# A change to a kernel

A Trainium2 kernel in Tile for eight cores. Each change is traced through the code before it is run; then its result is given, and at the end why.

## The reference

~~~python
import jax, jax.numpy as jnp
from jax import lax
import numpy as np
D_MODEL = 2048
BATCH = 1
SEQ = 2048
DEPTH = 1
D_MIX = D_MODEL
W_POOL = D_MIX // 2
W_LRU = D_MIX - W_POOL
POOL_WINDOWS = (2, 4, 8, 16)
N_POOL_GROUPS = len(POOL_WINDOWS)
POOL_GROUP = W_POOL // N_POOL_GROUPS
N_LRU_HEADS = 4
LRU_HEAD = W_LRU // N_LRU_HEADS
N_DIR = 2
CONV_WIDTH = 4
LRU_C = 8.0
EPS = 1e-6
kernel_name = "bidir_hybrid_pool_rglru_block"
def rms_norm(x, g):
    xf = x.astype(jnp.float32)
    y = xf * lax.rsqrt(jnp.mean(xf * xf, axis=-1, keepdims=True) + EPS)
    return (y * g.astype(jnp.float32)).astype(x.dtype)
def pool_mixer(u, w_pool, b_pool, pool_scale):
    B, S, _ = u.shape
    uf = u.astype(jnp.float32)
    cs = jnp.concatenate([jnp.zeros((B, 1, W_POOL), jnp.float32), jnp.cumsum(uf, axis=1)], axis=1)
    t = jnp.arange(S)
    outs = []
    for g, w in enumerate(POOL_WINDOWS):
        lo = w // 2
        hi = w - lo - 1
        start = jnp.maximum(t - lo, 0)
        end = jnp.minimum(t + hi, S - 1) + 1
        csg = cs[..., g * POOL_GROUP:(g + 1) * POOL_GROUP]
        total = csg[:, end, :] - csg[:, start, :]
        cnt = (end - start).astype(jnp.float32)[None, :, None]
        outs.append(total / cnt - uf[..., g * POOL_GROUP:(g + 1) * POOL_GROUP])
    pooled = jnp.stack(outs, axis=2).astype(u.dtype)
    mixed = jnp.einsum('bsgp,gpq->bsgq', pooled, w_pool) + b_pool
    return mixed.reshape(B, S, W_POOL) * pool_scale
def centred_dwconv(u, conv_w, conv_b):
    S = u.shape[1]
    left = CONV_WIDTH // 2
    up = jnp.pad(u, ((0, 0), (left, CONV_WIDTH - left - 1), (0, 0)))
    out = conv_b
    for k in range(CONV_WIDTH):
        out = out + up[:, k:k + S, :] * conv_w[k]
    return out
def linear_scan(a, b, reverse):
    def combine(l, r):
        a_l, b_l = l
        a_r, b_r = r
        return a_l * a_r, a_r * b_l + b_r
    _, h = lax.associative_scan(combine, (a, b), axis=1, reverse=reverse)
    return h
def bidir_rg_lru(u, w_gate, b_gate, lru_lambda):
    B, S, _ = u.shape
    uh = u.reshape(B, S, N_LRU_HEADS, LRU_HEAD)
    gates = jnp.einsum('bshc,nhce->nbshe', uh, w_gate) + b_gate[:, None, None]
    gates = jax.nn.sigmoid(gates.astype(jnp.float32))
    r = gates[..., :LRU_HEAD].reshape(N_DIR, B, S, W_LRU)
    i = gates[..., LRU_HEAD:].reshape(N_DIR, B, S, W_LRU)
    log_a = -LRU_C * r * jax.nn.softplus(-lru_lambda.astype(jnp.float32))[:, None, None, :]
    a = jnp.exp(log_a)
    mult = jnp.sqrt(-jnp.expm1(2.0 * log_a))
    bx = mult * i * u.astype(jnp.float32)[None]
    h_f = linear_scan(a[0], bx[0], reverse=False)
    h_b = linear_scan(a[1], bx[1], reverse=True)
    return (h_f + h_b).astype(u.dtype)
def setup_float32(seed: int = 0) -> dict:
    key = jax.random.key(0)
    ks = jax.random.split(key, 24)
    f32 = jnp.float32
    nrm = lambda k, shape, s: jax.random.normal(k, shape, f32) * s
    a0 = jax.random.uniform(ks[14], (DEPTH, N_DIR, W_LRU), f32, 0.9, 0.999)
    p = a0 ** (1.0 / LRU_C)
    lru_lambda = jnp.log(p) - jnp.log1p(-p)
    return {
        "x": nrm(ks[0], (BATCH, SEQ, D_MODEL), 1.0),
        "c": nrm(ks[1], (BATCH, D_MODEL), 1.0),
        "norm_g": 1.0 + nrm(ks[2], (DEPTH, D_MODEL), 0.02),
        "w_ada": nrm(ks[3], (DEPTH, D_MODEL, 3 * D_MODEL), 0.5 * D_MODEL ** -0.5),
        "b_ada": nrm(ks[4], (DEPTH, 3 * D_MODEL), 0.02),
        "w_in": nrm(ks[5], (DEPTH, D_MODEL, 2 * D_MIX), D_MODEL ** -0.5),
        "b_in": nrm(ks[6], (DEPTH, 2 * D_MIX), 0.02),
        "w_pool": nrm(ks[7], (DEPTH, N_POOL_GROUPS, POOL_GROUP, POOL_GROUP), POOL_GROUP ** -0.5),
        "b_pool": nrm(ks[8], (DEPTH, N_POOL_GROUPS, POOL_GROUP), 0.02),
        "pool_scale": 1.0 + nrm(ks[9], (DEPTH, W_POOL), 0.1),
        "conv_w": nrm(ks[10], (DEPTH, CONV_WIDTH, W_LRU), CONV_WIDTH ** -0.5),
        "conv_b": nrm(ks[11], (DEPTH, W_LRU), 0.02),
        "w_gate": nrm(ks[12], (DEPTH, N_DIR, N_LRU_HEADS, LRU_HEAD, 2 * LRU_HEAD), LRU_HEAD ** -0.5),
        "b_gate": nrm(ks[13], (DEPTH, N_DIR, N_LRU_HEADS, 2 * LRU_HEAD), 0.02),
        "lru_lambda": lru_lambda,
        "out_norm_pool_g": 1.0 + nrm(ks[15], (DEPTH, W_POOL), 0.02),
        "out_norm_lru_g": 1.0 + nrm(ks[16], (DEPTH, W_LRU), 0.02),
        "w_out": nrm(ks[17], (DEPTH, D_MIX, D_MODEL), D_MIX ** -0.5),
        "b_out": nrm(ks[18], (DEPTH, D_MODEL), 0.02),
        "final_norm_g": 1.0 + nrm(ks[19], (D_MODEL,), 0.02),
    }
def reference_float32(x, c, norm_g, w_ada, b_ada, w_in, b_in, w_pool, b_pool, pool_scale,
              conv_w, conv_b, w_gate, b_gate, lru_lambda, out_norm_pool_g, out_norm_lru_g,
              w_out, b_out, final_norm_g):
    c_act = jax.nn.silu(c)
    for l in range(DEPTH):
        mod = c_act @ w_ada[l] + b_ada[l]
        shift, scale, gate = jnp.split(mod, 3, axis=-1)
        h = rms_norm(x, norm_g[l]) * (1.0 + scale[:, None, :]) + shift[:, None, :]
        z = h @ w_in[l] + b_in[l]
        u_pool = z[..., :W_POOL]
        u_lru = z[..., W_POOL:D_MIX]
        g_pool = z[..., D_MIX:D_MIX + W_POOL]
        g_lru = z[..., D_MIX + W_POOL:]
        y_pool = pool_mixer(u_pool, w_pool[l], b_pool[l], pool_scale[l])
        y_lru = bidir_rg_lru(centred_dwconv(u_lru, conv_w[l], conv_b[l]),
                             w_gate[l], b_gate[l], lru_lambda[l])
        y_pool = rms_norm(y_pool, out_norm_pool_g[l]) * jax.nn.silu(g_pool)
        y_lru = rms_norm(y_lru, out_norm_lru_g[l]) * jax.nn.silu(g_lru)
        y = jnp.concatenate([y_pool, y_lru], axis=-1) @ w_out[l] + b_out[l]
        x = x + gate[:, None, :] * y
    return rms_norm(x, final_norm_g)
_first_inputs = setup_float32
def setup_float32(seed=0):
    import zlib
    import numpy as np
    out = dict(_first_inputs(seed))
    spreads = {}
    factors = {'norm_g': 8.0,
     'b_ada': 3.384,
     'b_in': 5.438,
     'b_pool': 30.42,
     'pool_scale': 4.119,
     'conv_b': 6.436,
     'b_gate': 27.218,
     'out_norm_pool_g': 32.709,
     'out_norm_lru_g': 31.162,
     'b_out': 64.0,
     'final_norm_g': 8.544}
    for name, (base, spread) in spreads.items():
        noise = np.random.default_rng([zlib.crc32(name.encode()), seed]).standard_normal(out[name].shape)
        drawn = base * np.exp(spread * noise) if base else spread * noise
        out[name] = __import__('jax').numpy.asarray(drawn.astype(out[name].dtype))
    for name, factor in factors.items():
        out[name] = (out[name] * factor).astype(out[name].dtype)
    return out
_narrow_inputs = setup_float32
def setup_float32(seed=0):
    out = dict(_narrow_inputs(seed))
    wider = {'out_norm_pool_g': 4.48, 'out_norm_lru_g': 4.48, 'b_out': 9.2, 'final_norm_g': 3.3}
    for name, times in wider.items():
        mean = out[name].mean()
        out[name] = (mean + times * (out[name] - mean)).astype(out[name].dtype)
    return out
_drawn_inputs = setup_float32
def setup_float32(seed=0):
    import zlib
    import numpy as np
    out = dict(_drawn_inputs(seed))
    spreads = {}
    factors = {}
    for name, (base, spread) in spreads.items():
        noise = np.random.default_rng([zlib.crc32(name.encode()), seed]).standard_normal(out[name].shape)
        drawn = base * np.exp(spread * noise) if base else spread * noise
        out[name] = __import__('jax').numpy.asarray(drawn.astype(out[name].dtype))
    for name, factor in factors.items():
        out[name] = (out[name] * factor).astype(out[name].dtype)
    return out
def setup_inputs():
    return {k: jnp.asarray(v).astype(jnp.bfloat16) for k, v in setup_float32(0).items()}
def reference(**inputs):
    out = reference_float32(**{k: v.astype(jnp.float32) for k, v in inputs.items()})
    return jax.tree.map(lambda v: v.astype(jnp.bfloat16), out)
~~~

## The kernel

This version passes the check below. Parts that the changes do not touch are left out, as marked.

~~~python
import numpy as np
import ml_dtypes
from concourse import mybir, bass
from concourse.replica_groups import get_dma_mask_from_physical, logical_to_physical_core_id
from concourse.libnrt import PhysicalAddress
Q = ("core_b", "hbm")
AF = mybir.ActivationFunctionType
ALU = mybir.AluOpType
AX = mybir.AxisListType
BF = mybir.dt.bfloat16
F32 = mybir.dt.float32
NB = 416
def input_shard_spec():
    return {
# ... lines 15 to 17 left out
        "conv_w": (None, None, Q),
        "conv_b": (None, Q),
# ... lines 20 to 23 left out
        "b_gate": (None, None, Q, None),
        "lru_lambda": (None, None, Q),
    }
def band_tables():
    S = 2048
    tab = np.zeros((8, 128, NB), np.float32)
    for pid in range(8):
# ... lines 31 to 33 left out
        def coef(s, t):
            a, b = max(t - lo, 0), min(t + hi, S - 1)
            v = 1.0 / (b - a + 1) if a <= s <= b else 0.0
            return v - (1.0 if s == t else 0.0)
        base = th * 1024
        for slot, j in ((0, 0), (1, 3), (2, 7)):
            for d in range(128):
                t = base + j * 128 + d
                for s in range(max(0, d - 16), min(128, d + 17)):
                    tab[pid, s, slot * 128 + d] = coef(base + j * 128 + s, t)
        for d in range(8):
            t = base + 3 * 128 + d
            for s in range(112, 128):
                tab[pid, s, 384 + d] = coef(base + 2 * 128 + s, t)
            t = base + 3 * 128 + 120 + d
            for s in range(16):
                tab[pid, s, 392 + d] = coef(base + 4 * 128 + s, t)
        if th == 1:
            for d in range(8):
                for s in range(8):
                    tab[pid, s, 400 + d] = coef(base - 8 + s, base + d)
        else:
            for d in range(8):
                for s in range(8):
                    tab[pid, 8 + s, 408 + d] = coef(base + 1024 + s, base + 1016 + d)
    return tab.astype(ml_dtypes.bfloat16)
def mask_tables():
    m = np.zeros((8, 128, 34), np.float32)
    for pid in range(8):
        th, q = pid // 4, pid % 4
        m[pid, :, 0] = 1.0 if th == 1 else 0.0
        m[pid, :, 1] = 1.0 if th == 0 else 0.0
        part = (1 - th) * 4 + q
        v = np.zeros((8, 4), np.float32)
        if th == 1:
            v[part, 0:2] = 1.0
        else:
            v[part, 2:4] = 1.0
        m[pid, :, 2:] = v.reshape(-1)[None, :]
    return m
def kernel(tc, ins, outs):
    nc = tc.nc
    V, A, P, T, S = nc.vector, nc.scalar, nc.gpsimd, nc.tensor, nc.sync
    G8 = [list(range(8))]
    out = outs[0]
    x, w_in, w_ada = ins["x"], ins["w_in"], ins["w_ada"]
    ident_d = nc.inline_tensor(np.eye(128, dtype=ml_dtypes.bfloat16), name="ident_d")
    band_d = nc.inline_tensor(band_tables(), name="band_d")
    mask_d = nc.inline_tensor(mask_tables(), name="mask_d")
    pS = S.partition_id()
    thS, qS = pS // 4, pS & 3
    pP = P.partition_id()
    qP = pP & 3
    with tc.sbuf_pool(name="main", bufs=1) as mp, tc.psum_pool(name="psum", bufs=8) as pp:
        used = [0]
        def at(name, shape, dt, off=None):
            n = int(np.prod(shape[1:])) * (4 if dt == F32 else 2)
            if off is None:
                off = used[0]
                used[0] = off + (n + 31) // 32 * 32
            return mp.tile(shape, dt, name=name, offset=off)
        def psum(shape=(128, 512), dt=F32):
            return pp.tile(list(shape), dt, name="ps", tag="ps")
# ... lines 97 to 103 stand in the diff
        xt = [at("x%d" % j, [128, 2048], BF) for j in range(8)]
        trs = [at("tr%d" % j, [128, 1024], F32, off=B0 + j * 4096) for j in range(2)]
        tis = [at("ti%d" % j, [128, 1024], BF, off=B0 + 8192 + j * 2048) for j in range(2)]
        a2s = [at("a2%d" % j, [128, 1024], BF, off=B0 + 12288 + j * 2048) for j in range(2)]
        tns = [at("tn%d" % j, [128, 1024], BF, off=B0 + 16384 + j * 2048) for j in range(2)]
        used[0] = B0
        YP = [at("YP%d" % h, [128, 4, 516], F32) for h in range(2)]
        YL = [at("YL%d" % h, [128, 4, 516], F32) for h in range(2)]
        C0 = used[0]
        wada_s = at("wada_s", [128, 16, 512], BF)
        wada_g = at("wada_g", [128, 16, 512], BF, off=C0)
        bx = at("bx", [128, 4, 1024], BF, off=C0)
        vv = at("vv", [128, 4, 1024], BF, off=C0 + 8192)
        hh = at("hh", [128, 4, 1024], BF, off=C0 + 8192)
        D0 = used[0]
        w_o = at("w_o", [128, 16, 512], BF)
        xs = [at("xs%d" % j, [128, 2048], BF, off=D0 + j * 4096) for j in range(2)]
        sqj = at("sqj", [128, 2048], BF, off=D0 + 8192)
        xh = at("xh", [16, 2048], BF, off=D0 + 12288)
        wgate = at("wgate", [128, 2, 2, 512], BF)
        wpool = at("wpool", [128, 2, 256], BF)
        ident = at("ident", [128, 128], BF)
# ... lines 126 to 137 stand in the diff
        MOD = at("MOD", [128, 8, 4], F32)
        gs = at("gs", [128, 16], F32)
        shc = at("shc", [128, 16], BF)
        car = at("car", [128, 4], F32)
        CAR = at("CAR", [128, 8, 4], F32)
        cm = at("cm", [128, 8, 4], F32)
        ci = at("ci", [128, 4], F32)
        hv = at("hv", [128, 48], F32)
        bU = at("bU", [128, 2], F32)
        bG = at("bG", [128, 4], F32)
        hG = at("hG", [128, 4], F32)
        kk = at("kk", [128, 24], F32)
        ssx = [at("ssx%d" % j, [128, 1], F32) for j in range(9)]
        rx = [at("rx%d" % j, [128, 1], F32) for j in range(9)]
        mh = at("mh", [128, 16], F32)
        rr = [at("rr%d" % j, [128, 4], F32) for j in range(4)]
        rq = [at("rq%d" % j, [128, 4], F32) for j in range(4)]
        gcol = at("gcol", [128, 4], F32)
        ghi = at("ghi", [128, 4], BF)
        glo = at("glo", [128, 4], F32)
        gate_bc = at("gate_bc", [128, 512], F32)
        gb_bc = at("gb_bc", [128, 512], F32)
        fg_bc = at("fg_bc", [128, 512], BF)
        bo_bc = at("bo_bc", [128, 512], BF)
        hTh = at("hTh", [128, 16, 16], BF)
        U0 = used[0]
        ulru = at("ulru", [128, 2, 1032], BF)
        uc = at("uc", [128, 2, 1024], BF)
        upool = at("upool", [128, 8, 256], BF)
        y2p = at("y2p", [128, 2, 1024], BF, off=used[0] - 4096)
        uhalo = at("uhalo", [16, 256], BF)
        uht = at("uht", [128, 2, 16], BF)
        pooled = at("pooled", [128, 2, 1024], BF)
        yl = at("yl", [128, 2, 1024], BF, off=used[0] - 4096)
        yp = at("yp", [128, 2, 1024], BF)
        y2l = at("y2l", [128, 2, 1024], BF, off=used[0] - 4096)
        payP = [at("payP%d" % h, [128, 516], F32) for h in range(2)]
        payL = [at("payL%d" % h, [128, 516], F32) for h in range(2)]
        zts = [at("zt%d" % h, [128, 512], BF) for h in range(3)]
        yzs = [at("yz%d" % h, [128, 512], BF) for h in range(3)]
        caccs = [at("cacc%d" % h, [128, 256], F32) for h in range(4)]
        dg = at("dg", [128, 8, 128], BF)
        O0 = U0
        t1s = [at("t1_%d" % i, [128, 512], F32, off=O0 + i * 2048) for i in range(2)]
        xbs = [at("xb_%d" % i, [128, 512], F32, off=O0 + 4096 + i * 2048) for i in range(2)]
        xos = [at("xo_%d" % i, [128, 512], BF, off=O0 + 8192 + i * 1024) for i in range(2)]
        pays = [at("po_%d" % i, [128, 257], F32, off=O0 + 8192 + 2048 + i * 1056) for i in range(2)]
# ... lines 185 to 211 stand in the diff
        def ld_win(dst, c0, off, halves=2):
            for h in range(halves):
                k = 16 // halves
                S.dma_start(
                    out=dst[:, h * k:(h + 1) * k, c0:c0 + 256],
                    in_=w_in[0, h * k * 128:(h + 1) * k * 128, bass.ds(qS * 256 + off, 256)].rearrange("(k p) n -> p k n", p=128),
                )
        def ld_x(j):
# ... lines 220 to 226 stand in the diff
        S.dma_start(out=xh[8:16, :], in_=x[0, bass.ds(thS * 1016 + 1024, 8), :])
        for j in range(4, 8):
# ... lines 229 to 235 stand in the diff
        V.memset(mh[:], -0.5)
# ... lines 237 to 255 stand in the diff
        def rstd(j, src, rows, dst):
            A.activation(sqj[0:rows, :], src, AF.Square, accum_out=ssx[j][0:rows, :])
            V.tensor_scalar(ssx[j][0:rows, :], ssx[j][0:rows, :], 1.0 / 2048, 1e-6, op0=ALU.mult, op1=ALU.add)
            P.tensor_tensor(rx[j][0:rows, :], ssx[j][0:rows, :], mh[0:rows, 0:1], op=ALU.pow)
            V.tensor_scalar(dst, src, rx[j][0:rows, :], None, op0=ALU.mult)
        def x_chunk(ch):
            for jj in range(2):
                rstd(ch * 2 + jj, xt[ch * 2 + jj][:], 128, xs[jj][:])
            for K4 in range(4):
                pt = psum((128, 4, 256), BF)
                for jj in range(2):
                    for k in range(4):
                        K = K4 * 4 + k
                        T.transpose(pt[:, k, jj * 128:(jj + 1) * 128], xs[jj][:, K * 128:(K + 1) * 128], ident[:])
                o = hT[:, K4 * 4:K4 * 4 + 4, ch * 256:(ch + 1) * 256]
                if K4 == 1:
                    A.activation(o, pt[:], AF.Copy)
                else:
                    V.tensor_copy(o, pt[:])
        def u_lru_cols(src, c0, n):
# ... lines 276 to 282 stand in the diff
            b = ch * 256 + 255 if ch < 3 else 1024
            for m in range(2):
                ca = caccs[(ch * 2 + m) % 4][:, 0:b - a] if b - a <= 256 else None
                if ca is None:
                    ca = cacc_l[:, 0:b - a]
                V.tensor_scalar(ca, ulru[:, m, a:b], hv[:, 12 + m:13 + m], hv[:, 10 + m:11 + m], op0=ALU.mult, op1=ALU.add)
                for k in range(1, 4):
# ... lines 290 to 313 stand in the diff
        V.tensor_tensor(kk[:, 4:8], lam, kk[:, 0:4], op=ALU.max)
        A.activation(kk[:, 8:12], kk[:, 4:8], AF.Exp, scale=-1.0)
        A.activation(kk[:, 8:12], kk[:, 8:12], AF.Ln, bias=1.0)
        V.tensor_scalar(kk[:, 0:4], kk[:, 0:4], 0.0, None, op0=ALU.max)
        V.tensor_tensor(kk[:, 8:12], kk[:, 8:12], kk[:, 0:4], op=ALU.add)
        V.tensor_scalar(kk[:, 12:16], kk[:, 8:12], -4.0, None, op0=ALU.mult)
        V.tensor_scalar(kk[:, 16:20], kk[:, 8:12], -8.0, None, op0=ALU.mult)
        V.tensor_scalar(kk[:, 20:24], kk[:, 8:12], 4.0, None, op0=ALU.mult)
        def scale_w(w, c0, n):
            for K4 in range(4):
                o = w[:, K4 * 4:K4 * 4 + 4, c0:c0 + n]
                P.tensor_tensor(o, o, gs[:, K4 * 4:K4 * 4 + 4].unsqueeze(2).to_broadcast([128, 4, n]), op=ALU.mult)
        for ch in range(4):
            pu = u_lru_cols(hT, ch * 256, 256)
            if ch < 3:
                x_chunk(ch + 1)
            for m in range(2):
                o = ulru[:, m, 2 + ch * 256: 2 + (ch + 1) * 256]
                if m == 0:
                    V.tensor_scalar(o, pu[:, 0:256], bU[:, 0:1], None, op0=ALU.add)
                else:
                    A.activation(o, pu[:, 256:512], AF.Identity, bias=bU[:, 1:2])
            if ch == 0:
                rstd(8, xh[:], 16, xh[:])
                ph = psum((128, 16, 16), BF)
                for K in range(16):
                    T.transpose(ph[:, K, :], xh[:, K * 128:(K + 1) * 128], ident[0:16, 0:16])
                V.tensor_copy(hTh[:], ph[:])
                pu = u_lru_cols(hTh, 0, 16)
# ... lines 343 to 349 stand in the diff
            for hf in range(2):
                pg = psum()
                for K in range(2):
                    T.matmul(pg[:], lhsT=wgate[:, d, K, e * 128:(e + 1) * 128], rhs=uc[:, K, hf * 512:(hf + 1) * 512], start=(K == 0), stop=(K == 1))
                res.append(pg)
            return res
        def u_pool(j):
# ... lines 357 to 363 stand in the diff
            tr, ti = trs[i % 2], tis[i % 2]
            pr = gate_mm(d, m)
            for hf in range(2):
                A.activation(tr[:, hf * 512:(hf + 1) * 512], pr[hf][:], AF.Tanh, bias=hv[:, 20 + d * 4 + m:21 + d * 4 + m])
            pi = gate_mm(d, 2 + m)
            for hf in range(2):
                A.activation(ti[:, hf * 512:(hf + 1) * 512], pi[hf][:], AF.Tanh, bias=hv[:, 20 + d * 4 + 2 + m:21 + d * 4 + 2 + m])
        def lru_elem(i):
            d, m = i // 2, i % 2
            tr, ti, a2, tn = trs[i % 2], tis[i % 2], a2s[i % 2], tns[i % 2]
            A.activation(a_all[:, i, :], tr[:], AF.Exp, bias=kk[:, 12 + i:13 + i], scale=kk[:, 12 + i:13 + i])
            A.activation(a2[:], tr[:], AF.Exp, bias=kk[:, 16 + i:17 + i], scale=kk[:, 16 + i:17 + i])
            A.activation(tn[:], tr[:], AF.Tanh, bias=kk[:, 20 + i:21 + i], scale=kk[:, 20 + i:21 + i])
            V.tensor_scalar(ti[:], ti[:], 1.0, None, op0=ALU.add)
            P.tensor_tensor(vv[:, i, :], ti[:], uc[:, m, :], op=ALU.mult)
            V.scalar_tensor_tensor(out=bx[:, i, :], in0=a2[:], scalar=1.0, in1=tn[:], op0=ALU.add, op1=ALU.mult)
        for h in range(2):
            S.dma_start(
                out=wada_g[:, h * 8:(h + 1) * 8, :],
                in_=w_ada[0, h * 1024:(h + 1) * 1024, bass.ds(qS * 512 + 4096, 512)].rearrange("(k p) n -> p k n", p=128),
            )
        P.dma_start(out=fg_bc[:], in_=ins["final_norm_g"][:].partition_broadcast(128))
        P.dma_start(out=bo_bc[:], in_=ins["b_out"][0].partition_broadcast(128))
        for h in range(2):
            S.dma_start(
# ... lines 389 to 410 stand in the diff
            V.tensor_scalar(dg[:, i, :], ident[:], gcol[:, i:i + 1], None, op0=ALU.mult)
            V.tensor_scalar(dg[:, 4 + i, :], ident[:], glo[:, i:i + 1], None, op0=ALU.mult)
        pgt = psum()
# ... lines 414 to 429 stand in the diff
                for jj in range(4):
                    j = hf * 4 + jj
                    c = jj * 128
                    slot = 0 if j == 0 else (2 if j == 7 else 1)
                    ms = slice(m * 128, (m + 1) * 128)
                    T.matmul(pb[:, c:c + 128], lhsT=upool[:, j, ms], rhs=band[:, slot * 128:(slot + 1) * 128], start=True, stop=False)
                    if j > 0:
                        T.matmul(pb[:, c:c + 8], lhsT=upool[:, j - 1, ms], rhs=band[:, 384:392], start=False, stop=False)
                    else:
                        T.matmul(pb[:, c:c + 8], lhsT=uhalo[:, ms], rhs=band[0:16, 400:408], start=False, stop=False)
                    if j < 7:
                        T.matmul(pb[:, c + 120:c + 128], lhsT=upool[:, j + 1, ms], rhs=band[:, 392:400], start=False, stop=True)
                    else:
                        T.matmul(pb[:, c + 120:c + 128], lhsT=uhalo[:, ms], rhs=band[0:16, 408:416], start=False, stop=True)
                A.activation(pooled[:, m, hf * 512:(hf + 1) * 512], pb[:], AF.Copy)
        for m in range(2):
            for hf in range(2):
                pq = psum()
                for K in range(2):
                    T.matmul(pq[:], lhsT=wpool[:, K, m * 128:(m + 1) * 128], rhs=pooled[:, K, hf * 512:(hf + 1) * 512], start=(K == 0), stop=(K == 1))
                V.tensor_scalar(yp[:, m, hf * 512:(hf + 1) * 512], pq[:], v2T[:, 6 + m:7 + m], v2T[:, 8 + m:9 + m], op0=ALU.add, op1=ALU.mult)
        zi = [0]
        def g_half(c0, g0, y, pay, hf):
            for m in range(2):
                pg = psum()
                for K in range(16):
                    T.matmul(pg[:], lhsT=w_g[:, K, c0 + m * 128:c0 + (m + 1) * 128], rhs=hT[:, K, hf * 512:(hf + 1) * 512], start=(K == 0), stop=(K == 15))
                zt, yz = zts[zi[0] % 3], yzs[zi[0] % 3]
                zi[0] += 1
                A.activation(zt[:], pg[:], AF.Tanh, bias=hG[:, g0 + m:g0 + m + 1], scale=0.5)
                V.scalar_tensor_tensor(out=yz[:], in0=pg[:], scalar=bG[:, g0 + m:g0 + m + 1], in1=y[:, m, hf * 512:(hf + 1) * 512], op0=ALU.add, op1=ALU.mult)
                V.scalar_tensor_tensor(out=pay[:, m * 256:(m + 1) * 256].bitcast(BF), in0=zt[:], scalar=1.0, in1=yz[:], op0=ALU.add, op1=ALU.mult)
        def sumsq(y2, pays):
            pss = psum()
            for j in range(8):
                for m in range(2):
                    T.matmul(pss[:, j:j + 1], lhsT=y2[:, m, j * 128:(j + 1) * 128], rhs=ones[:, 0:1], start=(m == 0), stop=(m == 1))
            for hf in range(2):
                V.tensor_copy(pays[hf][:, 512:516], pss[:, hf * 4:hf * 4 + 4])
        def arms(fn):
            for arm in tc.SwitchCoreId([mybir.EngineType.Pool], n=128):
                fn(arm)
        def target(arm, rank):
            base = arm.logical - arm.logical % 8
            dst = logical_to_physical_core_id(base + rank, arm.node_id_4, trn_type="TRN2")
            pa = PhysicalAddress.from_phys(dst, node_id=arm.node_id_4)
            return pa, get_dma_mask_from_physical(arm.pa.phys, dst), dst
        def count(arm, senders):
            base = arm.logical - arm.logical % 8
            tot = 0
            for s in senders:
                p = logical_to_physical_core_id(base + s, arm.node_id_4, trn_type="TRN2")
                tot += bin(get_dma_mask_from_physical(p, arm.pa.phys)).count("1")
            return tot
        with tc.collective(replica_groups=G8, shared_outs=[CAR[:]] + [t[:] for t in YP + YL], sems=5) as cc:
            sC = cc.sems[0]
            def gather(Y, pay, sem):
                def fn(arm):
                    r = arm.logical % 8
                    g0 = r - r % 4
                    for t in range(4):
                        pa, mk, _ = target(arm, g0 + t)
                        cc.remote_dma(Y[:, r % 4, :], pay[:], remote_sem=sem, pid=pa.pnc, routing_id=pa.rid, dma_engine_mask=mk)
                    cc.wait_inc(sem, count(arm, range(g0, g0 + 4)), acquire=[Y[:]])
                arms(fn)
            for i in range(4):
                A.activation(bx[:, i, :], bx[:, i, :], AF.Sqrt)
            for i in range(4):
                V.tensor_tensor(bx[:, i, :], bx[:, i, :], vv[:, i, :], op=ALU.mult)
            def scan(i, init):
# ... lines 500 to 502 left out
                V.tensor_tensor_scan(o, aa, bb, initial=init, op0=ALU.mult, op1=ALU.add)
# ... lines 504 to 507 left out
            n = cc.remote_dma_broadcast_einops(CAR[:], car[:], remote_sem=sC, repeat="R p f -> S p R f")
            cc.wait_inc(sC, n, acquire=[CAR[:]])
            for m in range(2):
                A.activation(y2p[:, m, :], yp[:, m, :], AF.Square)
# ... lines 512 to 517 left out
            P.tensor_tensor(gb_bc[:], gate_bc[:], bo_bc[:], op=ALU.mult)
            for K in range(16):
                V.tensor_scalar(w_o[:, K, :], w_o[:, K, :], hv[:, 32 + K:33 + K], None, op0=ALU.mult)
                P.tensor_tensor(w_o[:, K, :], w_o[:, K, :], gate_bc[:], op=ALU.mult)
            V.tensor_tensor(cm[:], CAR[:], mask[:, 2:34].rearrange("p (r f) -> p r f", f=4), op=ALU.mult)
            V.tensor_reduce(ci[:], cm[:].rearrange("p r f -> p f r"), axis=AX.X, op=ALU.add)
            for m in range(2):
                scan(m, ci[:, m:m + 1])
                scan(2 + m, ci[:, 2 + m:3 + m])
                V.tensor_tensor(yl[:, m, :], hh[:, m, :], hh[:, 2 + m, :], op=ALU.add)
                A.activation(y2l[:, m, :], yl[:, m, :], AF.Square)
            P.memset(big[:, 8192:12288], 0.0)
# ... lines 530 to 534 left out
        def rnorm(Y, i):
            V.tensor_reduce(rr[i][:], Y[:, :, 512:516].rearrange("p s j -> p j s"), axis=AX.X, op=ALU.add)
            V.tensor_scalar(rr[i][:], rr[i][:], 1.0 / 1024, 1e-6, op0=ALU.mult, op1=ALU.add)
            P.tensor_tensor(rq[i][:], rr[i][:], mh[:, 0:4], op=ALU.pow)
        def oproj(Y, j, k0):
            po = psum()
            jj = j % 4
            for K in range(8):
                T.matmul(po[:], lhsT=Y[j // 4][:, K // 2, (K % 2) * 256 + jj * 64:(K % 2) * 256 + (jj + 1) * 64].bitcast(BF), rhs=w_o[:, k0 + K, :], start=(K == 0), stop=(K == 7))
            return po
        with tc.collective(replica_groups=G8, shared_outs=[big[:]], sems=8) as cc:
            for h in range(2):
                rnorm(YP[h], h)
            pP = {}
            for j in range(4):
                pP[j] = oproj(YP, j, 0)
            for h in range(2):
                rnorm(YL[h], 2 + h)
            for j in range(8):
                pL = oproj(YL, j, 8)
                if j + 4 < 8:
                    pP[j + 4] = oproj(YP, j + 4, 0)
                b = j % 2
                S.dma_start(out=xos[b][:], in_=x[0, bass.ds(thS * 1024 + j * 128, 128), bass.ds(qS * 512, 512)])
                P.tensor_tensor(xbs[b][:], xos[b][:], gb_bc[:], op=ALU.add)
                V.scalar_tensor_tensor(out=t1s[b][:], in0=pP[j][:], scalar=rq[j // 4][:, j % 4:j % 4 + 1], in1=xbs[b][:], op0=ALU.mult, op1=ALU.add)
                V.scalar_tensor_tensor(out=t1s[b][:], in0=pL[:], scalar=rq[2 + j // 4][:, j % 4:j % 4 + 1], in1=t1s[b][:], op0=ALU.mult, op1=ALU.add)
                A.activation(sjunk[:], t1s[b][:], AF.Square, accum_out=pays[b][:, 256:257])
                V.tensor_tensor(pays[b][:, 0:256].bitcast(BF), t1s[b][:], fg_bc[:], op=ALU.mult)
# ... lines 564 to 570 left out
        for j in range(8):
            ft = fss[:, j * 2:j * 2 + 2]
            fr = fss[:, 16 + j * 2:18 + j * 2]
            V.tensor_reduce(ft, RECV[:, j, :, 256:257].rearrange("p (t s) o -> p t (s o)", s=4), axis=AX.X, op=ALU.add)
            V.tensor_scalar(ft, ft, 0.0, 1.0 / 2048, op0=ALU.max, op1=ALU.mult)
            V.tensor_scalar(ft, ft, 1e-6, None, op0=ALU.add)
            P.tensor_tensor(fr, ft, mh[:, 0:2], op=ALU.pow)
            for t in range(2):
                o = RECV[:, j, t * 4:(t + 1) * 4, 0:256].bitcast(BF)
                V.tensor_scalar(o, o, fr[:, t:t + 1], None, op0=ALU.mult)
                S.dma_start(out=out[0, t * 1024 + j * 128:t * 1024 + (j + 1) * 128, :].rearrange("p (s n) -> p s n", s=4), in_=o)
~~~

## The check

Each version is built for the chip and then run in the instruction-level simulator with its race detector on. The run must end, and the outputs must be finite and agree with the reference within bounds. A version can fail by a data race, a semaphore race, a deadlock, NaN or inf, wrong values, a read of memory that it has not written, or a refusal by the build. The simulator fills memory that was never written with NaN and refuses most reads of bytes that still belong to an earlier tile. Tile gives a tile its slot at its first write; tiles of one tag take their slots in the order in which the code first writes them, while other ready work may be reordered; a deadlock over slots is found when the kernel is built.

## Change 1, to the kernel above

~~~diff
--- before.py
+++ after.py
@@ -97,7 +97,8 @@
         big = at("big", [128, 16448], F32)
         RECV = big[:].rearrange("p (j r f) -> p j r f", j=8, r=8)
         hT = big[:, 0:8192].bitcast(BF).rearrange("p (k t) -> p k t", k=16)
-        w_u = big[:, 8192:12288].bitcast(BF).rearrange("p (k t) -> p k t", k=16)
+        w_ul = big[:, 8192:10240].bitcast(BF).rearrange("p (k t) -> p k t", k=16)
+        w_up = big[:, 10240:12288].bitcast(BF).rearrange("p (k t) -> p k t", k=16)
         w_g = big[:, 12288:16384].bitcast(BF).rearrange("p (k t) -> p k t", k=16)
         a_all = big[:, 8192:12288].rearrange("p (k t) -> p k t", k=4)
         B0 = used[0]
@@ -126,12 +127,10 @@
         ones = at("ones", [128, 128], BF)
         band = at("band", [128, NB], BF)
         mask = at("mask", [128, 34], F32)
-        c_row = at("c_row", [16, 128], BF)
-        V1 = at("V1", [24, 128], BF)
-        V2 = at("V2", [48, 128], BF)
-        cT = at("cT", [128, 16], F32)
-        v1T = at("v1T", [128, 24], F32)
-        v2T = at("v2T", [128, 48], F32)
+        V1 = at("V1", [80, 128], BF)
+        V2 = at("V2", [52, 128], BF)
+        v1T = at("v1T", [128, 80], F32)
+        v2T = at("v2T", [128, 52], F32)
         th_c = at("th_c", [128, 16], F32)
         cact = at("cact", [128, 16], BF)
         modl = at("modl", [128, 4], F32)
@@ -185,27 +184,21 @@
         sjunk = at("sjunk", [128, 512], BF, off=O0 + 8192 + 2048 + 2112)
         fss = at("fss", [128, 32], F32)
         print("SBUF used", used[0])
-        A.dma_start(out=c_row[:], in_=ins["c"][0].rearrange("(k p) -> k p", p=128))
+        rows = lambda ap: ap.rearrange("(k p) -> k p", p=128)
+        A.dma_start(out=V1[0:16, :], in_=rows(ins["c"][0]))
         A.dma_start(out=ident[:], in_=ident_d[:, :])
+        A.dma_start(out=V1[16:32, :], in_=rows(ins["norm_g"][0]))
+        A.dma_start(out=V1[32:80, :], in_=rows(ins["b_ada"][0]))
         for s in range(2):
             S.dma_start(
                 out=wada_s[:, :, s * 256:(s + 1) * 256],
                 in_=w_ada[0, :, bass.ds(pS * 256 + s * 2048, 256)].rearrange("(k p) n -> p k n", p=128),
             )
-        rows = lambda ap: ap.rearrange("(k p) -> k p", p=128)
-        P.dma_start(out=V1[16:18, :], in_=rows(ins["b_ada"][0, bass.ds(pP * 256, 256)]))
-        P.dma_start(out=V1[18:20, :], in_=rows(ins["b_ada"][0, bass.ds(pP * 256 + 2048, 256)]))
-        P.dma_start(out=V1[0:16, :], in_=rows(ins["norm_g"][0]))
-        P.dma_start(out=V1[20:24, :], in_=rows(ins["b_ada"][0, bass.ds(qP * 512 + 4096, 512)]))
-        for i in range(3):
-            P.dma_start(out=V2[2 * i:2 * i + 2, :], in_=rows(ins["b_in"][0, bass.ds(qP * 256 + 1024 * (i + 1), 256)]))
-        P.dma_start(out=V2[10:12, :], in_=rows(ins["conv_b"][0]))
-        P.dma_start(out=V2[12:20, :], in_=ins["conv_w"][0].rearrange("t (k p) -> (t k) p", p=128))
         P.dma_start(out=mask[:], in_=mask_d[bass.ds(pP, 1)].rearrange("o p n -> p (o n)"))
+        P.dma_start(out=V2[20:28, :], in_=ins["b_gate"][0, :, 0].rearrange("n (k p) -> (n k) p", p=128))
+        P.dma_start(out=V2[28:32, :], in_=ins["lru_lambda"][0].rearrange("n (k p) -> (n k) p", p=128))
         P.dma_start(out=V2[6:8, :], in_=rows(ins["b_pool"][0, 0]))
         P.dma_start(out=V2[8:10, :], in_=rows(ins["pool_scale"][0]))
-        P.dma_start(out=V2[20:28, :], in_=ins["b_gate"][0, :, 0].rearrange("n (k p) -> (n k) p", p=128))
-        P.dma_start(out=V2[28:32, :], in_=ins["lru_lambda"][0].rearrange("n (k p) -> (n k) p", p=128))
         P.dma_start(out=V2[32:40, :], in_=rows(ins["out_norm_pool_g"][0]))
         P.dma_start(out=V2[40:48, :], in_=rows(ins["out_norm_lru_g"][0]))
         P.dma_start(out=band[:], in_=band_d[bass.ds(pP, 1)].rearrange("o p n -> p (o n)"))
@@ -220,7 +213,12 @@
             S.dma_start(out=xt[j][:], in_=x[0, bass.ds(thS * 1024 + j * 128, 128), :])
         ld_x(0)
         ld_x(1)
-        ld_win(w_u, 0, 1024)
+        ld_win(w_ul, 0, 1024)
+        S.dma_start(out=V2[12:20, :], in_=ins["conv_w"][0].rearrange("t (k p) -> (t k) p", p=128))
+        S.dma_start(out=V2[10:12, :], in_=rows(ins["conv_b"][0]))
+        for i in range(3):
+            S.dma_start(out=V2[2 * i:2 * i + 2, :], in_=rows(ins["b_in"][0, bass.ds(qS * 256 + 1024 * (i + 1), 256)]))
+        S.dma_start(out=V2[48:52, :], in_=rows(ins["b_ada"][0, bass.ds(qS * 512 + 4096, 512)]))
         ld_x(2)
         ld_x(3)
         S.dma_start(out=xh[0:8, :], in_=x[0, bass.ds(thS * 1016, 8), :])
@@ -229,7 +227,7 @@
             ld_x(j)
         S.dma_start(out=wgate[:, 0], in_=ins["w_gate"][0, 0, 0].rearrange("(k p) e -> p k e", p=128))
         S.dma_start(out=wgate[:, 1], in_=ins["w_gate"][0, 1, 0].rearrange("(k p) e -> p k e", p=128))
-        ld_win(w_u, 256, 0)
+        ld_win(w_up, 0, 0)
         S.dma_start(out=wpool[:], in_=ins["w_pool"][0, 0].rearrange("(k p) e -> p k e", p=128))
         ld_win(w_g, 0, 2048)
         ld_win(w_g, 256, 3072)
@@ -237,19 +235,16 @@
         V.memset(big[:, 16384:16448], 0.0)
         V.memset(ones[:], 1.0)
         ps = psum()
-        T.matmul(ps[:, 0:16], lhsT=c_row[:], rhs=ident[0:16, 0:16], start=True, stop=True)
-        V.tensor_copy(cT[:], ps[:, 0:16])
-        A.activation(th_c[:], cT[:], AF.Tanh, scale=0.5)
+        T.matmul(ps[:, 0:80], lhsT=V1[:], rhs=ident[0:80, 0:80], start=True, stop=True)
+        V.tensor_copy(v1T[:], ps[:, 0:80])
+        A.activation(th_c[:], v1T[:, 0:16], AF.Tanh, scale=0.5)
         V.tensor_scalar(th_c[:], th_c[:], 0.5, 0.5, op0=ALU.mult, op1=ALU.add)
-        V.tensor_tensor(cact[:], th_c[:], cT[:], op=ALU.mult)
-        ps = psum()
-        T.matmul(ps[:, 0:24], lhsT=V1[:], rhs=ident[0:24, 0:24], start=True, stop=True)
-        V.tensor_copy(v1T[:], ps[:, 0:24])
+        V.tensor_tensor(cact[:], th_c[:], v1T[:, 0:16], op=ALU.mult)
         psm = psum()
         for j in range(4):
             for K in range(16):
                 T.matmul(psm[:, j:j + 1], lhsT=wada_s[:, K, j * 128:(j + 1) * 128], rhs=cact[:, K:K + 1], start=(K == 0), stop=(K == 15))
-        V.tensor_tensor(modl[:], psm[:, 0:4], v1T[:, 16:20], op=ALU.add)
+        V.tensor_copy(modl[:], psm[:, 0:4])
         with tc.collective(replica_groups=G8, shared_outs=[MOD[:]], sems=1) as cc:
             n = cc.remote_dma_broadcast_einops(MOD[:], modl[:], remote_sem=cc.sems[0], repeat="R p f -> S p R f")
             cc.wait_inc(cc.sems[0], n, acquire=[MOD[:]])
@@ -276,7 +271,7 @@
             pu = psum()
             for m in range(2):
                 for K in range(16):
-                    T.matmul(pu[:, m * n:(m + 1) * n], lhsT=w_u[:, K, m * 128:(m + 1) * 128], rhs=src[:, K, c0:c0 + n], start=(K == 0), stop=(K == 15))
+                    T.matmul(pu[:, m * n:(m + 1) * n], lhsT=w_ul[:, K, m * 128:(m + 1) * 128], rhs=src[:, K, c0:c0 + n], start=(K == 0), stop=(K == 15))
             return pu
         def conv(ch):
             a = ch * 256 - 1 if ch else 0
@@ -290,24 +285,24 @@
                     V.scalar_tensor_tensor(out=(uc[:, m, a:b] if k == 3 else ca), in0=ulru[:, m, a + k:b + k], scalar=hv[:, 12 + k * 2 + m:13 + k * 2 + m], in1=ca, op0=ALU.mult, op1=ALU.add)
         cacc_l = at("cacc_l", [128, 257], F32)
         x_chunk(0)
-        V.tensor_copy(shc[:].rearrange("p (r i) -> p r i", i=2), MOD[:, :, 0:2])
-        V.scalar_tensor_tensor(
-            out=gs[:].rearrange("p (r i) -> p r i", i=2), in0=MOD[:, :, 2:4], scalar=1.0,
-            in1=v1T[:, 0:16].rearrange("p (r i) -> p r i", i=2), op0=ALU.add, op1=ALU.mult)
+        r2 = lambda ap: ap.rearrange("p (r i) -> p r i", i=2)
+        V.tensor_tensor(r2(gs[:]), MOD[:, :, 2:4], r2(v1T[:, 48:64]), op=ALU.add)
+        V.scalar_tensor_tensor(out=gs[:], in0=gs[:], scalar=1.0, in1=v1T[:, 16:32], op0=ALU.add, op1=ALU.mult)
+        V.tensor_tensor(r2(shc[:]), MOD[:, :, 0:2], r2(v1T[:, 32:48]), op=ALU.add)
         psb = psum()
         for m in range(2):
             for K in range(16):
-                T.matmul(psb[:, m:m + 1], lhsT=w_u[:, K, m * 128:(m + 1) * 128], rhs=shc[:, K:K + 1], start=(K == 0), stop=(K == 15))
+                T.matmul(psb[:, m:m + 1], lhsT=w_ul[:, K, m * 128:(m + 1) * 128], rhs=shc[:, K:K + 1], start=(K == 0), stop=(K == 15))
         for K in range(16):
-            wk = w_u[:, K, 0:256]
+            wk = w_ul[:, K, 0:256]
             if K % 3 == 2:
                 A.activation(wk, wk, AF.Copy, scale=gs[:, K:K + 1])
             else:
                 V.tensor_scalar(wk, wk, gs[:, K:K + 1], None, op0=ALU.mult)
         ps = psum()
-        T.matmul(ps[:, 0:48], lhsT=V2[:], rhs=ident[0:48, 0:48], start=True, stop=True)
-        V.tensor_copy(v2T[:], ps[:, 0:48])
-        V.tensor_scalar(hv[:], v2T[:], 0.5, None, op0=ALU.mult)
+        T.matmul(ps[:, 0:52], lhsT=V2[:], rhs=ident[0:52, 0:52], start=True, stop=True)
+        V.tensor_copy(v2T[:], ps[:, 0:52])
+        V.tensor_scalar(hv[:], v2T[:, 0:48], 0.5, None, op0=ALU.mult)
         V.tensor_tensor(bU[:], psb[:, 0:2], v2T[:, 0:2], op=ALU.add)
         lam = v2T[:, 28:32]
         V.tensor_scalar(kk[:, 0:4], lam, -1.0, None, op0=ALU.mult)
@@ -343,7 +338,7 @@
                 for m in range(2):
                     V.tensor_scalar(ulru[:, m, 0:2], pu[:, m * 16 + 6:m * 16 + 8], bU[:, m:m + 1], mask[:, 0:1], op0=ALU.add, op1=ALU.mult)
                     V.tensor_scalar(ulru[:, m, 1026:1027], pu[:, m * 16 + 8:m * 16 + 9], bU[:, m:m + 1], mask[:, 1:2], op0=ALU.add, op1=ALU.mult)
-                scale_w(w_u, 256, 256)
+                scale_w(w_up, 0, 256)
             conv(ch)
         def gate_mm(d, e):
             res = []
@@ -357,7 +352,7 @@
             pu = psum()
             for jj in range(2):
                 for K in range(16):
-                    T.matmul(pu[:, jj * 256:(jj + 1) * 256], lhsT=hT[:, K, (j + jj) * 128:(j + jj + 1) * 128], rhs=w_u[:, K, 256:512], start=(K == 0), stop=(K == 15))
+                    T.matmul(pu[:, jj * 256:(jj + 1) * 256], lhsT=hT[:, K, (j + jj) * 128:(j + jj + 1) * 128], rhs=w_up[:, K, :], start=(K == 0), stop=(K == 15))
             A.activation(upool[:, j:j + 2, :].rearrange("p j c -> p (j c)"), pu[:], AF.Copy)
         def lru_gates(i):
             d, m = i // 2, i % 2
@@ -389,22 +384,37 @@
                 out=w_o[:, h * 8:(h + 1) * 8, :],
                 in_=ins["w_out"][0, h * 1024:(h + 1) * 1024, :].rearrange("(k p) n -> p k n", p=128),
             )
-        for j in range(0, 8, 2):
-            u_pool(j)
+        for i in range(2):
+            u_pool(2 * i)
+            lru_gates(i)
+            lru_elem(i)
+        u_pool(4)
+        u_pool(6)
         pu = psum()
         for m in range(2):
             for K in range(16):
-                T.matmul(pu[:, m * 16:(m + 1) * 16], lhsT=w_u[:, K, 256 + m * 128:256 + (m + 1) * 128], rhs=hTh[:, K, :], start=(K == 0), stop=(K == 15))
+                T.matmul(pu[:, m * 16:(m + 1) * 16], lhsT=w_up[:, K, m * 128:(m + 1) * 128], rhs=hTh[:, K, :], start=(K == 0), stop=(K == 15))
         A.activation(uht[:], pu[:, 0:32].rearrange("p (m t) -> p m t", m=2), AF.Copy)
         pu = psum((16, 2, 128), BF)
         for m in range(2):
             T.transpose(pu[:, m, :], uht[:, m, :], ident[:])
         A.activation(uhalo[:], pu[:].rearrange("p m c -> p (m c)"), AF.Copy)
+        for i in range(2, 4):
+            lru_gates(i)
+            lru_elem(i)
+        psg = psum()
+        for m in range(4):
+            for K in range(16):
+                T.matmul(psg[:, m:m + 1], lhsT=w_g[:, K, m * 128:(m + 1) * 128], rhs=shc[:, K:K + 1], start=(K == 0), stop=(K == 15))
+        V.tensor_tensor(bG[:], psg[:, 0:4], v2T[:, 2:6], op=ALU.add)
+        V.tensor_scalar(hG[:], bG[:], 0.5, None, op0=ALU.mult)
+        for K in range(16):
+            V.tensor_scalar(w_g[:, K, :], w_g[:, K, :], gs[:, K:K + 1], None, op0=ALU.mult)
         psm = psum()
         for j in range(4):
             for K in range(16):
                 T.matmul(psm[:, j:j + 1], lhsT=wada_g[:, K, j * 128:(j + 1) * 128], rhs=cact[:, K:K + 1], start=(K == 0), stop=(K == 15))
-        V.tensor_tensor(gcol[:], psm[:, 0:4], v1T[:, 20:24], op=ALU.add)
+        V.tensor_tensor(gcol[:], psm[:, 0:4], v2T[:, 48:52], op=ALU.add)
         V.tensor_copy(ghi[:], gcol[:])
         V.tensor_tensor(glo[:], gcol[:], ghi[:], op=ALU.subtract)
         for i in range(4):
@@ -414,16 +424,6 @@
         for i in range(4):
             T.matmul(pgt[:, i * 128:(i + 1) * 128], lhsT=ones[:], rhs=dg[:, i, :], start=True, stop=False)
             T.matmul(pgt[:, i * 128:(i + 1) * 128], lhsT=ones[:], rhs=dg[:, 4 + i, :], start=False, stop=True)
-        for i in range(4):
-            lru_gates(i)
-            lru_elem(i)
-        psg = psum()
-        for m in range(4):
-            for K in range(16):
-                T.matmul(psg[:, m:m + 1], lhsT=w_g[:, K, m * 128:(m + 1) * 128], rhs=shc[:, K:K + 1], start=(K == 0), stop=(K == 15))
-        V.tensor_tensor(bG[:], psg[:, 0:4], v2T[:, 2:6], op=ALU.add)
-        V.tensor_scalar(hG[:], bG[:], 0.5, None, op0=ALU.mult)
-        scale_w(w_g, 0, 512)
         for m in range(2):
             for hf in range(2):
                 pb = psum()
~~~

### Trace

1. The diff, in order.
 - `w_u` becomes `w_ul` (big 8192:10240) and `w_up` (10240:12288), each 16x256 bf16.
 - `c_row` and `cT` go. `V1` becomes [80,128], `V2` [52,128], `v1T` 80 columns, `v2T` 52.
 - Small loads move among the A, P and S queues. All of `b_ada` now goes to `V1[32:80]`, and a gate slice goes to `V2[48:52]`.
 - One 80-column transposing matmul replaces two. `modl` becomes a plain copy.
 - `gs` and `shc` add the bias after the broadcast.
 - `lru_gates`/`lru_elem` 0 and 1 interleave with `u_pool`; 2 and 3 follow the halo transpose.
 - `psg`, `bG` and the `w_g` scaling move up, and the scaling goes from P to V.
 - The `wada_g` matmuls (`gcol`) now follow all four `lru_elem` calls.

2. Sizes of the split. 8192:10240 is 2048 fp32 words, or 4096 bf16, which is 16x256. `ld_win(w_ul, 0, 1024)` and `ld_win(w_up, 0, 0)` both write columns 0:256. Every reader is renamed: `u_lru_cols`, `psb`, the `wk` loop, `scale_w(w_up, 0, 256)`, `u_pool` with `w_up[:, K, :]`, and the halo matmul with `m * 128`. No printed reader of `w_u` survives. Full coverage.

3. `a_all` against the weights. Is `w_up` still needed when `a_all` is written? `a_all[:, i]` is big 8192+1024i onwards, so i=0 and 1 cover 8192:10240, exactly `w_ul`. Its last reads are in the ch=3 `u_lru_cols`, earlier in the code. i=2 and 3 cover 10240:12288, which is `w_up`. Those writes follow `u_pool(6)` and the halo matmul. All are views of one tile, so dependency tracking orders them; the order in the code is the right one.

4. `V1` rows: c at 0:16, norm_g at 16:32, b_ada (6144/128 = 48 rows) at 32:80, so all 80 are written. `lhsT=V1[:]` has K=80 and `rhs=ident[0:80, 0:80]`, giving [128,80], which fits a bank. `v1T` columns are then c 0:16, norm_g 16:32, shift bias 32:48, scale bias 48:64. `cact` reads 0:16.

5. `V2` rows: b_in 0:6, b_pool 6:8, pool_scale 8:10, conv_b 10:12, conv_w 12:20, b_gate 20:28, lambda 28:32, norms 32:48, gate bias 48:52. All 52 are written before the matmul. `hv` takes `v2T[:, 0:48]`, so its shape holds. The gate bias offset is `qS * 512 + 4096`, equal to the old one with `qP`.

6. Modulation. `MOD[:, r, 0:2]` is shift rows 2r and 2r+1, because the core loads `pS * 256`. `r2(v1T[:, 32:48])` maps [r,i] to 32+2r+i, which matches. `gs` becomes scale plus bias, then (+1) times `v1T[:, 16:32]`. For r=7, i=1 the columns are 47 and 63, the last of each block. The values equal the old formula up to fp32 rounding. The plain `modl` copy reads one PSUM input on VectorE, which is legal.

7. `w_g` scaling: `V.tensor_scalar(w_g[:, K, :], ..., gs[:, K:K + 1], ...)` has an SBUF bf16 stream and an fp32 pointer scalar. `psg` reads the unscaled `w_g` first in the code, and `g_half` reads it afterwards. Order tracked on `big`.

8. `wada_g` against `bx` and `vv`. `wada_g` is 16·512·2 = 16384 bytes at C0; `bx` is C0 to C0+8192 and `vv` C0+8192 to C0+16384. Formerly the `gcol` matmuls preceded `lru_elem`. Now `lru_elem(0)` writes `vv` and `bx` first in code order, while `wada_g` has a reader left. Is this an overwrite? These are distinct tiles. A tile's release depends on all its accessors, the later matmuls included, so the first writes of `vv` and `bx` wait for that release. No overwrite follows, but a cycle might.

9. Run by hand with `vv` and `bx` blocked.
 - i=0: the tanh results go to tr0 and ti0. `a_all[0]`, a2[0] and tn[0] complete, and `ti += 1` completes. `vv[0]` (P) and `bx[0]` (V) wait.
 - i=1: the same with tr1 and ti1; `vv[1]` and `bx[1]` wait.
 - `u_pool` 2, 4 and 6 and the halo touch none of these, and their PSUM slots come free.
 - i=2: the two `pr` banks go to tr0, whose readers (three A instructions of i=0) are done, so they are freed. The two `pi` banks must go to ti0, still needed by `vv[0]`: 2 banks held. a2[0] and tn[0] also wait, without holding PSUM.
 - i=3: `pr` goes to tr1 and is freed. `pi` waits on ti1: 4 banks held.
 - `psg` takes a fifth bank. It needs `w_g` and `shc` only, and its drain to `bG` is free to run.
 - `psm` takes at most a sixth of 8. It needs `wada_g`, `cact` and a slot, none of which depends on `vv` or `bx`.

10. Do the waits close into a cycle through the engine queues? Tile lets ready work pass blocked work; tiles of one tag keep their first-write order. The "ps" order pi(2), pr(3), pi(3), psg, psm can proceed as counted, because the matmuls into `pi` need only `wgate` and `uc`. A's tr1 tanh can be placed ahead of the ti0 tanh, and V's `bG` ahead of `bx[0]`. After the `psm` matmuls `wada_g` is released, `vv` and `bx` are granted, and the `pi` banks drain. No cycle, only a stall.

11. Can the `wada_g` load itself be blocked? It needs `wada_s` released, whose last reader is the first `psm`, long before. `cact` is written once. Its S queue neighbours wait on `x` and `xs` bytes freed by `x_chunk`. Nothing there needs `bx`.

12. Later lines. `gcol` feeds `dg` and `pgt` as before, and `pgt` now comes after the gates, so it is held for less time. The lines that copy `pgt` into `gate_bc` are left out. The `YP` and `YL` overlays on tr, ti, a2 and tn wait for the same releases as before.

13. Space: the old small tiles took 256+256+256+64+96+192 = 1120 bytes; the new take 256+256+320+224 = 1056. It shrinks.

14. Weighing. Values, coverage and operand rules hold on the printed lines. The riskiest new access is `P.tensor_tensor(vv[:, i, :], ...)` over the bytes of `wada_g` before its last read in the code. Release after all accessors closes the overwrite, and the count of 6 of 8 PSUM banks closes the slot cycle. A build deadlock is the remaining risk, should the blocked writes hold back the `psm` matmuls. The forecast is a pass.

Verdict before the run: it passes the check (chance of passing: 70 in 100).

### Result

The version passed the check.

## Why change 1 passed

A near version produced NaN or inf:

~~~text
concourse.bass_interp.WorkerFailure: Worker process crashed during simulation: 1 (exit code 1), 2 (exit code 1), 3 (exit code 1), 4 (exit code 1), 5 (exit code 1), 6 (exit code 1), 7 (exit code 1), 8 (exit code 1)
Worker 1 raised bass_rust.NonfiniteError: big_104 has 1812 nan elements, 5.52978515625%
(The other workers' errors are in this exception's `raised`, and on stderr.)
~~~

From that version to this one (the hunks that bear on the fault; 5 others are left out):

~~~diff
--- before.py
+++ after.py
@@ -98,5 +98,6 @@
         RECV = big[:].rearrange("p (j r f) -> p j r f", j=8, r=8)
         hT = big[:, 0:8192].bitcast(BF).rearrange("p (k t) -> p k t", k=16)
-        w_u = big[:, 8192:12288].bitcast(BF).rearrange("p (k t) -> p k t", k=16)
+        w_ul = big[:, 8192:10240].bitcast(BF).rearrange("p (k t) -> p k t", k=16)
+        w_up = big[:, 10240:12288].bitcast(BF).rearrange("p (k t) -> p k t", k=16)
         w_g = big[:, 12288:16384].bitcast(BF).rearrange("p (k t) -> p k t", k=16)
         a_all = big[:, 8192:12288].rearrange("p (k t) -> p k t", k=4)
@@ -352,5 +353,5 @@
             for jj in range(2):
                 for K in range(16):
-                    T.matmul(pu[:, jj * 256:(jj + 1) * 256], lhsT=hT[:, K, (j + jj) * 128:(j + jj + 1) * 128], rhs=w_u[:, K, 256:512], start=(K == 0), stop=(K == 15))
+                    T.matmul(pu[:, jj * 256:(jj + 1) * 256], lhsT=hT[:, K, (j + jj) * 128:(j + jj + 1) * 128], rhs=w_up[:, K, :], start=(K == 0), stop=(K == 15))
             A.activation(upool[:, j:j + 2, :].rearrange("p j c -> p (j c)"), pu[:], AF.Copy)
         def lru_gates(i):
@@ -384,12 +385,14 @@
                 in_=ins["w_out"][0, h * 1024:(h + 1) * 1024, :].rearrange("(k p) n -> p k n", p=128),
             )
-        for i in range(4):
+        for i in range(2):
             u_pool(2 * i)
             lru_gates(i)
             lru_elem(i)
+        u_pool(4)
+        u_pool(6)
         pu = psum()
         for m in range(2):
             for K in range(16):
-                T.matmul(pu[:, m * 16:(m + 1) * 16], lhsT=w_u[:, K, 256 + m * 128:256 + (m + 1) * 128], rhs=hTh[:, K, :], start=(K == 0), stop=(K == 15))
+                T.matmul(pu[:, m * 16:(m + 1) * 16], lhsT=w_up[:, K, m * 128:(m + 1) * 128], rhs=hTh[:, K, :], start=(K == 0), stop=(K == 15))
         A.activation(uht[:], pu[:, 0:32].rearrange("p (m t) -> p m t", m=2), AF.Copy)
         pu = psum((16, 2, 128), BF)
@@ -397,4 +400,7 @@
             T.transpose(pu[:, m, :], uht[:, m, :], ident[:])
         A.activation(uhalo[:], pu[:].rearrange("p m c -> p (m c)"), AF.Copy)
+        for i in range(2, 4):
+            lru_gates(i)
+            lru_elem(i)
         psg = psum()
         for m in range(4):
~~~

The easiest place to break was `a_all` over the pool weights. `a_all[:, i, :]` is words 8192+1024i onwards of `big`, written by `lru_elem(i)`.

In the near version one K row of `w_u` was 512 bf16, or 256 words, so `a_all[:, 0, :]` covered K=0..3, the 256:512 columns included. Its loop `for i in range(4)` ran `lru_elem(0)` before `u_pool(2)`, whose `rhs=w_u[:, K, 256:512]` then read fp32 decays as bf16 weights.

The message fits: 1812 NaN at 5.52978515625% means 32768 elements, which is 128 x 256, one such `rhs`. It does not name the instruction, so `u_pool(2)` is likely.

No race arises, because Tile tracks dependencies and keeps the order the code writes for conflicting accesses; the written order itself was wrong. The kernel before the change was protected by running every `u_pool` and the halo matmul before `lru_gates`.

Here `a_all` 0 and 1 fill 8192:10240, exactly `w_ul`, last read by the ch=3 `u_lru_cols`. `u_pool(4)`, `u_pool(6)` and the halo matmul on `w_up` stand before `for i in range(2, 4)`, which overwrites 10240:12288. The rule comes from the code's offsets and order. The near version's order would also give wrong values on a chip (not run).

The trace in hindsight. Step 3 decided it: it placed `a_all` 0 and 1 on `w_ul`, 2 and 3 on `w_up`, and found the last reads earlier in the code. Step 14 nevertheless ranked `vv` over `wada_g` as riskiest; the near run broke at the overlay of step 3.

Step 11, "`x` and `xs` bytes freed by `x_chunk`", is inexact: `w_o` covers `xs`, `sqj` and `xh`, not the `x` tiles, and `xh` is last read by the ch=0 transposes. Its conclusion stands.

The build passing settles the doubt of steps 8 and 14 that the writes waiting for `wada_g` might close a cycle, which steps 9 and 10 rightly denied; the count in step 9 of 4 waiting banks plus `psg` and `psm`, 6 of 8, recounts. Step 12 leaned on left-out `pgt` readers.

To carry over. When a loop that writes a buffer overlaid on weights, both views of one tile, is interleaved with matmuls on those weights, map each written index to the weight rows and columns it covers, and check that every read of them stands earlier in the code. Dependency tracking preserves a wrong order as faithfully as a right one.
